# A change to a kernel

A Trainium2 kernel in raw Bass. Each change is traced through the code before it is run; then its result is given, and at the end why.

## The inputs

From the reference program:

~~~python
D_MODEL = 1024
BATCH = 1
SEQ = 1024
DEPTH = 1
DEC_BATCH = 8
DEC_SEQ = 1
PAST_LEN = 8192
PAGE_SIZE = 128
MLA_HEADS = 8
MLA_NOPE = 64
MLA_ROPE = 32
MLA_VDIM = 64
Q_LORA = 384
KV_LORA = 256
HG_HEADS = 4
HG_DK = 128
HG_DV = 128
HG_CHUNK = 32
MLA_WIDTH = MLA_HEADS * MLA_VDIM
HG_QK = HG_HEADS * HG_DK
HG_WIDTH = HG_HEADS * HG_DV
MIX_WIDTH = MLA_WIDTH + HG_WIDTH
OFF_CKV = Q_LORA
OFF_KR = OFF_CKV + KV_LORA
OFF_HG = OFF_KR + MLA_ROPE
IN_COLS = OFF_HG + 2 * HG_QK + 2 * HG_WIDTH
MEM_TOKENS = 256
MEM_HEADS = 4
MEM_HDIM = 128
D_FF = 2816
CONV_W = 3
Q_BLOCK = 128
ROPE_BASE = 10000.0
EPS = 1e-6
kernel_name = 'hybrid_mla_hgrn2_decode_step'
~~~

The reference program's inputs, by name, type and shape:

~~~text
x_prompt: float32 [1, 1024, 1024]
x_sample: float32 [8, 1, 1024]
mem_prompt: float32 [1, 256, 1024]
cache_ckv: float32 [1, 640, 128, 256]
cache_krope: float32 [1, 640, 128, 32]
page_table: int32 [8, 64]
cache_mem_k: float32 [1, 8, 256, 4, 128]
cache_mem_v: float32 [1, 8, 256, 4, 128]
state_hgrn: float32 [1, 8, 4, 128, 128]
state_conv: float32 [1, 8, 2, 2816]
norm_mix: float32 [1, 1024]
w_in: float32 [1, 1024, 2720]
norm_q: float32 [1, 384]
norm_kv: float32 [1, 256]
w_uq: float32 [1, 384, 8, 96]
w_uk: float32 [1, 256, 8, 64]
w_uv: float32 [1, 256, 8, 64]
hg_lb_raw: float32 [2, 512]
norm_hg: float32 [1, 128]
w_out: float32 [1, 1024, 1024]
norm_memx: float32 [1, 1024]
norm_mem: float32 [1, 1024]
w_mq: float32 [1, 1024, 4, 128]
w_mk: float32 [1, 1024, 4, 128]
w_mv: float32 [1, 1024, 4, 128]
w_mo: float32 [1, 4, 128, 1024]
norm_ffn: float32 [1, 1024]
w_up: float32 [1, 1024, 5632]
conv_w: float32 [1, 3, 2816]
conv_b: float32 [1, 2816]
w_down: float32 [1, 2816, 1024]
norm_final: float32 [1024]
~~~

## The kernel

This version passes the check below. Parts that the changes do not touch are left out, as marked.

~~~python
from contextlib import ExitStack
import numpy as np
import concourse.bass as bass
from concourse import mybir
ALU = mybir.AluOpType
ACT = mybir.ActivationFunctionType
AX = mybir.AxisListType.X
F32 = mybir.dt.float32
F32R = mybir.dt.float32r
I32 = mybir.dt.int32
U32 = mybir.dt.uint32
P = 128
D = 1024
KD = D // P
T = 1024
NT = T // P
NS = 8
TT = T + NS
# ... lines 19 to 27 left out
HG = 4
# ... lines 29 to 38 left out
NF = FF // P
# ... lines 40 to 49 left out
FPARTS = [range(0, 5), range(5, 10), range(10, 14), range(14, 18), range(18, 22)]
FSLOTS = 6
# ... lines 52 to 54 left out
def build_program(nc, i, o):
    ctx = ExitStack()
    with ctx:
# ... lines 58 to 66 left out
        def place(start, end, *items):
            out = []
            for name, shape, dt in items:
                out.append(at(name, shape, dt, start))
                start += (size(shape) + 31) // 32 * 32
            assert start <= end, (items[-1][0], start - end)
            return out
        ident = keep("ident", [P, P])
# ... lines 75 to 86 left out
        small = keep("small", [P, 128])
        idx = keep("idx", [P, GT], I32)
        XT0 = top[0]
        XT = keep("XT", [P, KD, TT])
        W0 = top[0]
# ... lines 92 to 97 left out
        SQ = keep("SQ", [P, TT])
# ... lines 99 to 101 left out
        XH = keep("XH", [P, KD, TT], F32R)
        XL = keep("XL", [P, KD, TT], F32R)
        A1 = B0 = top[0]
        B1 = 229344
        PS = ctx.enter_context(nc.psum_tensor("PS", [P, 8, 512], F32))
        xstage = place(B0, B1, *[(f"xstage{n}", [P, D], F32) for n in range(NT + 1)])
# ... lines 108 to 118 stand in the diff
            B0 + HG * TT * 4, B1, ("cqr", [P, KQ, TT], F32), ("ckvT", [P, KV, TT], F32), ("trig", [P, TT], F32),
            ("cqh", [P, KQ, TT], F32R), ("cql", [P, KQ, TT], F32R))
        R1 = B0 + HG * TT * 4
        Q0 = R1 + KQ * TT * 4
        ckh, ckl0 = place(R1, Q0, ("ckh", [P, KV, TT], F32R), ("ckl0", [P, TT], F32R))
        Pr = place(R1, Q0, *[(f"Pr{n}", [P, T], F32) for n in range(2)])
        PT0, = place(R1 + KV * TT * 4, Q0, ("PT0", [P, NT, P], F32))
        MO, V, PT1 = place(Q0, B1, ("MO", [P, 4, TT], F32), ("V", [P, NT, 512], F32), ("PT1", [P, NT, P], F32))
        V1 = Q0 + 4 * TT * 4
        kro, ckvos = place(V1 + 16384, B1, ("kro", [P, NT + 1, ROPE], F32), ("ckvos", [NS, KVL], F32))
        ckvo, = place(S0, S0 + 2 * 4128, ("ckvo", [P, NT, KVL], F32))
        PTr = [PT0, PT1]
        qT, kT = place(A0, A1, ("qT", [P, H, TT], F32), ("kT", [P, H, TT], F32))
# ... lines 132 to 138 left out
        rc0, rk0, KRT0, KPT0 = place(W0, S0, *page(0), ("KRT0", [P, 512], F32), ("KPT0", [P, 1024], F32))
        rc1, rk1, KRT1, KPT1, KPT2, qlatR, qlat, qr = place(
            XT0, W0, *page(1), ("KRT1", [P, 512], F32), *[(f"KPT{n}", [P, 1024], F32) for n in (1, 2)],
            ("qlatR", [P, 2 * KV * 2, NS, H], F32), ("qlat", [P, KV, NS, H], F32), ("qr", [P, NS, H], F32))
        Oacc, sel32, rc2, rk2, rc3, rk3, KPT3, KPT4 = place(
            A0, A1, ("Oacc", [P, NS, KVL + 4], F32), ("sel32", [P, 32], F32), *page(2), *page(3), *[(f"KPT{n}", [P, 1024], F32) for n in (3, 4)])
        pieces, rk4 = place(R1, Q0, ("pieces", [P, 4, 512], F32), ("rk4", [P, GP, ROPE], F32))
        rc4, Og = place(V1, B1, ("rc4", [P, GP, KVL], F32), ("Og", [P, NG, KVL], F32))
        rc, rk = [rc0, rc1, rc2, rc3, rc4], [rk0, rk1, rk2, rk3, rk4]
        KPT, KRT = [KPT0, KPT1, KPT2, KPT3, KPT4], [KRT0, KRT1]
        wukT = at("wukT", [P, H, KVL], F32, XT0 + (GP * (KVL + ROPE) + 512) * 4)
        Ps = place(S0, S0 + 4128, *[(f"Ps{n}", [P, 512], F32) for n in range(2)])
        PTs = place(S0 + 2 * 4128, S0 + 3 * 4128, *[(f"PTs{n}", [P, 4, P], F32) for n in range(2)])
# ... lines 152 to 188 left out
        def sem(name):
            return ctx.enter_context(nc.semaphore(name))
        psum_full = {"d": sem("dense_full"), "r": sem("rec_full")}
        freed = {n: sem(f"freed_{n}") for n in ("v", "s", "ms", "rv", "rs")}
# ... lines 193 to 201 left out
        sb_in, sb_out, hst_out = sem("sb_in"), sem("sb_out"), sem("hst_out")
# ... lines 203 to 205 left out
        b_new, b_exp, b_nexp, chain_new = [sem(n) for n in ("b_new", "b_exp", "b_nexp", "chain_new")]
        gate_new, g_exp, g_den, g_rec, qk_new = [sem(n) for n in ("gate_new", "g_exp", "g_den", "g_rec", "qk_new")]
# ... lines 208 to 212 left out
        xt_out, xt_back = sem("xt_out"), sem("xt_back")
# ... lines 214 to 230 left out
        uses, nth, last_of = {}, {"d": 0, "r": 0, "v": 0, "s": 0, "ms": 0, "rv": 0, "rs": 0}, {}
# ... lines 232 to 240 left out
        def use_dense(key, by="v"):
# ... lines 242 to 248 left out
        def full(eng, key):
            eng.wait_ge(psum_full[uses[key][5]], uses[key][0])
        def emptied(eng, key):
            eng.wait_ge(freed[uses[key][2]], uses[key][3])
        def bank(key, n=0):
            return PS[:, uses[key][1][n], :]
        def chunks(key, lo=0, hi=P, n=CH):
# ... lines 256 to 322 left out
        def weights(j):
            name, k = jobs[j][0], jobs[j][1]
            if in_last(name):
# ... lines 326 to 328 left out
                home, part = (ring_place[job_no[("a", NF - 1)]] + (c - 4) // 2) % 2, slice(512 * (c % 2), 512 * (c % 2) + 512)
# ... lines 330 to 344 left out
        def use_rec(key, by):
            rec_bank[0] ^= 1
            use(key, [6 + rec_bank[0]], by)
        def plan_recurrence(h):
            use_rec(("tk", h, 0), "rs"), use_rec(("tk", h, 1), "rs")
# ... lines 350 to 363 stand in the diff
            use_rec(("sot", h), "rv")
        for h in range(HG):
            for name in ("f", "g", "q", "i"):
                use_dense((name, h))
                if (name, h) == ("f", 0):
# ... lines 369 to 499 left out
        def load_weight(sp, j):
# ... lines 501 to 504 left out
            for c0, src in jobs[j][2]:
                m = src.shape[-1]
                sp.dma_start(wtile(wraw, j, jobs[j][1])[:, :, c0:c0 + m], src).then_inc(w_in_sem[j % 2], 16)
# ... lines 508 to 529 left out
        def _(sp):
            sp.dma_start(ident[:, :], i["ident"]).then_inc(ident_in, 16)
# ... lines 532 to 539 left out
            sp.dma_start(kept, XT[:, :, :].rearrange("p k t -> p (k t)")).then_inc(xt_out, 16)
            sp.dma_start(o["conv_sample"][0, :, 0], i["state_conv"][0, :, 1]).then_inc(cs_out, 16)
            for j in range(2, len(jobs)):
                load_weight(sp, j)
                if j == job_no[("out", 1)]:
                    full(sp, ("go", GT - 1))
                    sp.wait_ge(xt_out, 16)
                    sp.dma_start(XT[:, :, :].rearrange("p k t -> p (k t)"), kept).then_inc(xt_back, 16)
                if j % 4 == 2 and 4 < j <= 4 * HG + 2:
# ... lines 549 to 552 left out
                    sp.dma_start(SB[:, :, :], i["state_hgrn"][0, :, h].rearrange("b k v -> k b v")).then_inc(sb_in, 16)
# ... lines 554 to 595 left out
        def sequence_values(eng, step, b):
# ... lines 597 to 600 left out
            eng.tensor_tensor(Oacc[:, b, 0:KVL], Og[:, 0, :], Og[:, 1, :], ALU.add).then_inc(seq_o, 1)
        @block.gpsimd
        def _(gp):
            steps = [0]
            def step(ins):
                steps[0] += 1
                ins.then_inc(pstep, 1)
                gp.wait_ge(pstep, steps[0])
# ... lines 609 to 622 left out
            def load_pages(g):
                if g == 0:
                    emptied(gp, "idx")
                    gp.wait_ge(xt_out, 16)
# ... lines 627 to 641 left out
            gp.memset(small[:, 0:32], 1.0).then_inc(ones_set, 1)
# ... lines 643 to 655 left out
        def _(pe):
            def begin(key):
                for by, n in uses[key][4]:
                    pe.wait_ge(freed[by], n)
            def end(ins, stream="d"):
                ins.then_inc(psum_full[stream], 1)
# ... lines 662 to 694 left out
            def turn(key, tiles):
                begin(key)
                at_ = 0
                for tile in tiles:
                    w = tile.shape[0]
                    ins = pe.transpose(bank(key)[0:tile.shape[1], at_:at_ + w], tile, ident[0:w, 0:w])
                    at_ += w
                end(ins, uses[key][5])
# ... lines 703 to 717 left out
            def hg_turn_keys(h, half):
                pe.wait_ge(qk_new, h + 1)
                turn(("tk", h, half), [t2[:, (4 * half + n) * P:(4 * half + n + 1) * P] for n in range(4)])
            def hg_turn_values(h, half):
                emptied(pe, ("i", h))
                turn(("tv", h, half), [v0[:, (4 * half + n) * P:(4 * half + n + 1) * P] for n in range(4)])
            def hg_scores(h, half):
                key = ("a", h, half)
                begin(key)
                for n in range(4):
# ... lines 728 to 755 stand in the diff
                emptied(pe, ("o", h, half))
                turn(("ot", h, half), [AT[:, half, n, :] for n in range(4)])
            def hg_sample_turn(h):
# ... lines 759 to 776 stand in the diff
            def recurrence(h, slot):
                if slot in (0, 1):
                    hg_turn_keys(h, slot)
                elif slot == 2:
                    hg_scores(h, 0)
                elif slot in (3, 4):
# ... lines 783 to 811 stand in the diff
                    dense((name, h), XH, XL, mix_ready, then=lambda t: recurrence(h - 1, 8 * n + t) if h
                          else sample_sums("mix") if (name, t) == ("g", 0) else None)
                    if (name, h) == ("f", 0):
                        prompt_sums("mix")
            for n, name in enumerate((("cq", 0), ("cq", 1), ("cq", 2), ("ckv", 0))):
                dense(name, XH, XL, mix_ready, then=lambda t: recurrence(HG - 1, 8 * n + t))
# ... lines 818 to 829 left out
            for n in range(NT):
                key = ("v", n)
                begin(key)
                for c in range(KV):
                    ins = pe.matmul(bank(key), ckvT[:, c, n * P:n * P + P], wuv[:, c, :], start=(c == 0), stop=(c == KV - 1))
                end(ins)
                if n < 4:
                    turn(("ckvo", 2 * n), [ckvT[:, c, m * P:m * P + P] for m in (2 * n, 2 * n + 1) for c in range(KV)])
                elif n == 4:
                    begin("kro")
                    for m in range(NT):
                        ins = pe.transpose(bank("kro")[:, m * ROPE:m * ROPE + ROPE], trig[96:P, m * P:m * P + P], ident[96:P, 96:P])
                    end(ins)
# ... lines 843 to 877 left out
            def latent_queries(n):
                if n == 8:
                    pe.wait_ge(wuk_in, 16)
                    pe.wait_ge(xt_out, 16)
# ... lines 882 to 913 left out
            def part_scores(g):
# ... lines 915 to 917 left out
                for r in range(4):
                    q4 = slice(32 * r, 32 * r + 32)
                    pe.matmul(PS[0:H, r, :], qr[q4, b, :], kr[q4, :], start=True, stop=False, skip_group_check=True,
                              tile_position=(32 * r, 0))
# ... lines 922 to 1111 left out
            def end_part(cc, c, part):
# ... lines 1113 to 1117 left out
                for f in part:
                    t, slot, first, final = f - FPARTS[last][0], f % FSLOTS, f == FPARTS[last][0], f == NF - 1
# ... lines 1120 to 1155 left out
        def _(act):
            steps = [0]
            def step(ins):
                steps[0] += 1
                ins.then_inc(sstep, 1)
                act.wait_ge(sstep, steps[0])
            def rstd_rows(key, out, width):
# ... lines 1163 to 1170 left out
                act.activation(out, out, ACT.Exp, scale=-0.5).then_inc(freed["s"], 1)
            def rstd_columns(stage, out, width, between=lambda: None):
# ... lines 1173 to 1175 left out
                act.activation(SS[:, 0:T], PS[:, b:b + 2, :].rearrange("p b n -> p (b n)"), ACT.Identity, bias=eps[:, 0:1], scale=1.0 / width).then_inc(freed["s"], 1)
# ... lines 1177 to 1179 left out
                act.activation(SS[:, T:TT], bank(key)[:, 0:NS], ACT.Identity, bias=eps[:, 0:1], scale=1.0 / width).then_inc(freed["s"], 1)
# ... lines 1181 to 1186 left out
            def split_and_square(stage, gain, src, hi, ready, n):
                for k in range(n):
                    ready(k)
                    act.activation(hi[:, k, :], src[:, k, :], ACT.Copy, scale=gains[:, gain + k:gain + k + 1]).then_inc(hi_done, 1)
                    if k:
                        if k > 1:
                            act.wait_ge(ss_done, ss_before[stage] + k - 1)
                        act.activation(SQ[:, 0:src.shape[2]], src[:, k, :], ACT.Square).then_inc(sq_done, 1)
# ... lines 1195 to 1198 left out
            def x_out(n):
# ... lines 1200 to 1202 left out
                act.activation(XT[:, 0:4, n * P:n * P + w], bank(key)[:, 0:4 * w].rearrange("p (k t) -> p k t", k=4),
                               ACT.Copy).then_inc(freed["s"], 1)
# ... lines 1205 to 1222 left out
            for k in range(KD):
# ... lines 1224 to 1228 left out
                act.activation(XH[:, k, :], XT[:, k, :], ACT.Copy, scale=gains[:, k:k + 1]).then_inc(hi_done, 1)
# ... lines 1230 to 1234 left out
            step(act.activation(small[:, 0:rows], small[:, 0:rows], ACT.Identity, bias=eps[:, 0:1], scale=1.0 / D))
            step(act.activation(small[:, 16:16 + rows], small[:, 0:rows], ACT.Ln))
            act.activation(small[:, 16:16 + rows], small[:, 16:16 + rows], ACT.Exp, scale=-0.5).then_inc(rstd_raw, 1)
# ... lines 1238 to 1240 left out
            b = uses["stat_mix"][1][0]
            act.activation(RB1[:, 0:T], PS[:, b:b + 2, :].rearrange("p b n -> p (b n)"), ACT.Copy).then_inc(freed["s"], 1)
            full(act, ("stat_mix", "samples"))
            act.activation(RB1[:, T:TT], bank("stat_mix")[:, 0:NS], ACT.Copy).then_inc(freed["s"], 1)
            def turned_out(h, name, half, dst):
                key = (name, h, half)
                full(act, key)
                act.activation(dst[:, 4 * half:4 * half + 4, :].rearrange("p n v -> p (n v)"), bank(key), ACT.Copy).then_inc(freed["rs"], 1)
# ... lines 1249 to 1257 stand in the diff
                act.wait_ge(o_ms, 2 * h + half + 1)
# ... lines 1259 to 1268 stand in the diff
                act.wait_ge(ready, n)
                step(act.activation(out, den, ACT.Ln))
                act.activation(out, out, ACT.Exp, scale=-1.0).then_inc(done, 1)
            for h in range(HG + 1):
                r, here = h - 1, h < HG
# ... lines 1274 to 1315 stand in the diff
            act.wait_ge(ss_done, ss_before["q"] + 1)
            act.activation(SQ[:, :], cqr[:, 2, :], ACT.Square).then_inc(sq_done, 1)
            act.wait_ge(ss_done, ss_before["q"] + 2)
            emptied(act, ("ckv", 0))
            act.activation(SQ[:, :], ckvT[:, 0, :], ACT.Square).then_inc(kv_sq, 1)
            act.wait_ge(sb_out, 16 * HG)
            act.wait_ge(hst_out, 16 * HG)
# ... lines 1323 to 1326 left out
            for k in range(KQ):
                act.wait_ge(cq_new, k + 1)
                act.activation(cqh[:, k, :], cqr[:, k, :], ACT.Copy, scale=gains[:, 40 + k:41 + k]).then_inc(hi_done, 1)
            def nope_out(p2):
                key = ("un", p2)
                full(act, key)
                act.activation(by3(qT[0:NOPE, 2 * p2, :]), chunks(key, 0, 64), ACT.Copy, scale=SCALE)
                act.activation(by3(qT[0:NOPE, 2 * p2 + 1, :]), chunks(key, 64, P), ACT.Copy, scale=SCALE).then_inc(freed["s"], 1)
            def rope_keys(heads):
                for h in heads:
                    ins = act.activation(kT[NOPE:QK, h, :], trig[96:P, :], ACT.Copy)
                return ins
            def keys_out(p2):
                key = ("uk", p2)
                full(act, key)
                act.activation(by3(kT[0:NOPE, 2 * p2, :]), chunks(key, 0, 64), ACT.Copy)
                act.activation(by3(kT[0:NOPE, 2 * p2 + 1, :]), chunks(key, 64, P), ACT.Copy).then_inc(freed["s"], 1)
# ... lines 1344 to 1347 left out
            for c in range(KV):
                act.wait_ge(kv_new, c + 1)
                act.activation(ckh[:, c, :], ckvT[:, c, :], ACT.Copy).then_inc(kv_hi, 1)
# ... lines 1351 to 1357 left out
            act.activation(kro[:, 0:NT, :].rearrange("p n r -> p (n r)"), bank("kro")[:, 0:NT * ROPE], ACT.Copy).then_inc(freed["s"], 1)
            full(act, "krs")
            act.activation(kro[0:NS, NT, :], bank("krs")[0:NS, 0:ROPE], ACT.Copy).then_inc(freed["s"], 1)
# ... lines 1361 to 1366 left out
            def exp_scores(n, u):
# ... lines 1368 to 1373 left out
                act.activation(Pr[n % 2][:, 0:w], PS[:, b0:b0 + 2, :].rearrange("p b k -> p (b k)")[:, 0:w], ACT.Exp,
                               bias=small[:, 96 + n % 4:97 + n % 4], accum_out=small[:, 100 + n % 4:101 + n % 4]).then_inc(freed["s"], 1)
            def copy_out(key, out, src):
                full(act, key)
                act.activation(out, src, ACT.Copy).then_inc(freed["s"], 1)
# ... lines 1379 to 1381 left out
            for n, u in enumerate(units):
# ... lines 1383 to 1390 left out
                act.activation(PTr[n % 2][:, 0:m, :].rearrange("p m q -> p (m q)"), bank(("pt", u, 0))[:, 0:m * P], ACT.Copy).then_inc(freed["s"], 1)
                if n + 2 < len(units):
                    exp_scores(n + 2, units[n + 2])
                if h % 2:
                    key = ("po", q, h // 2)
                    full(act, key)
                    act.activation(MO[:, h // 2, q * P:q * P + P], bank(key)[:, 0:P], ACT.Copy).then_inc(freed["s"], 1)
                if n in (8, 10):
                    act.wait_ge(xt_out, 16)
# ... lines 1400 to 1404 left out
            def group_exp(g):
# ... lines 1406 to 1408 left out
                act.activation(Ps[g % 2][:, :].rearrange("p (t r c) -> p r t c", t=4, r=4),
                               bank(("ps", g)).rearrange("p (r t c) -> p r t c", t=4, r=4), ACT.Exp, bias=nmax[:, g:g + 1], accum_out=lsum[:, g:g + 1])\
                   .then_inc(freed["s"], 1)
# ... lines 1412 to 1417 left out
            def cat_high(n):
                t = (n + 4) % KD
                src = MO[:, t, :] if t < 4 else HGO[:, t - 4, :]
                act.activation(CHi[:, t, :], src, ACT.Copy).then_inc(cat_hi, 1)
# ... lines 1422 to 1464 left out
            def memory_exp(n):
# ... lines 1466 to 1472 left out
                ins.then_inc(freed["ms"], 1)
            memory_exp(0)
            memory_exp(1)
            def memory_high(n):
                q, hp = munits[n]
                full(act, ("mpo", n))
                act.activation(omh[:, 2 * hp:2 * hp + 2, q * P:q * P + P], bank(("mpo", n))[:, 0:2 * P].rearrange("p (h q) -> p h q", h=2),
                               ACT.Copy).then_inc(om_hi, 1)
            for n in range(len(munits)):
# ... lines 1482 to 1488 left out
                if n == 12:
                    act.wait_ge(s_max, 1)
                    act.activation(scr[0:32, :], bank("sct")[0:32, 0:MT], ACT.Exp, bias=small[0:32, 40:41],
                                   accum_out=small[0:32, 41:42]).then_inc(freed["s"], 1)
            memory_high(len(munits) - 1)
            full(act, "spo")
            act.activation(omh[:, :, T:TT], bank("spo")[:, 0:32].rearrange("p (h b) -> p h b", b=NS), ACT.Copy).then_inc(om_hi, 1)
# ... lines 1496 to 1499 left out
            for f in range(NF):
# ... lines 1501 to 1504 left out
                act.activation(SQ[:, :], SQ[:, :], ACT.Exp, scale=-1.0).then_inc(conv_seed, 1)
                act.wait_ge(act_new, f + 1)
                act.activation(acth[:, f % FSLOTS, :], ct[:, :], ACT.Copy).then_inc(act_hi, 1)
            def end_rows(cc, c):
# ... lines 1509 to 1512 left out
                else:
                    if c > 2:
                        act.wait_ge(end_ss, (KD - 1) * cc + c - 2)
                    act.activation((SQ, RB2)[c % 2][:, a:b], XT[:, c, a:b], ACT.Square).then_inc(end_sq, 1)
                act.activation(XG[:, c, a:b], XT[:, c, a:b], ACT.Copy, scale=gains[:, 32 + c:33 + c]).then_inc(end_xg, 1)
            def end_rstd(cc):
# ... lines 1519 to 1527 left out
                ins.then_inc(freed["s"], 1)
                emptied(act, key)
            def rows_out(n):
# ... lines 1531 to 1535 left out
                act.activation(yst[n % 4][0:w, 0:512], bank(key)[0:w, :], ACT.Copy, scale=small[0:w, n:n + 1]).then_inc(freed["s"], 1)
# ... lines 1537 to 1555 left out
        def _(ve):
            steps = [0]
            def step(ins):
                steps[0] += 1
                ins.then_inc(vstep, 1)
                ve.wait_ge(vstep, steps[0])
            def bc(ap, axis, n):
                shape = list(ap.shape)
                return ap.unsqueeze(axis).broadcast_to(shape[:axis] + [n] + shape[axis:])
            taken = {"v": 0, "rv": 0}
            def take(ins, by="v"):
                taken[by] += 1
                ins.then_inc(freed[by], 1)
            def take_now(ins, by="v"):
                take(ins, by)
                ve.wait_ge(freed[by], taken[by])
# ... lines 1572 to 1578 left out
            for n in range(NT + 1):
                if n == 4:
                    full(ve, "cst")
                    ve.wait_ge(rows_in, 16 * ROWS)
                    ve.tensor_copy(pager[:, :].rearrange("g (a b) -> g a b", b=8), bc(pages[:, :], 2, 8)).then_inc(pg_new, 1)
# ... lines 1584 to 1587 left out
            def split_and_sum(gain, src, hi, lo, n, before=lambda k: None):
                w = src.shape[2]
                for k in range(n):
# ... lines 1591 to 1597 left out
                    if k:
# ... lines 1599 to 1601 left out
                        ve.tensor_tensor(SS[:, 0:w], SS[:, 0:w], SQ[:, 0:w], ALU.add).then_inc(ss_done, 1)
# ... lines 1603 to 1614 left out
            ve.scalar_tensor_tensor(out=r, in0=var, scalar=1.5, in1=r, op0=ALU.add, op1=ALU.mult).then_inc(rstd_new, 1)
# ... lines 1616 to 1618 left out
            ve.tensor_tensor(SS[:, 0:T].rearrange("p (n t) -> p n t", n=NT), bc(ident[:, :], 1, NT), bc(small[:, 16:24], 2, P), ALU.mult).then_inc(ss_done, 1)
# ... lines 1620 to 1627 left out
            step(ve.memset(RM[:, :], 1.0))
            step(ve.memset(RM[:, :].rearrange("p (c t) -> p c t", t=CK)[:, :, 0:1], 0.0))
            raw = [1]
            def refine(key, r, w=TT):
                if (key, "samples") in uses:
# ... lines 1633 to 1639 left out
                ve.scalar_tensor_tensor(out=r, in0=var, scalar=1.5, in1=r, op0=ALU.add, op1=ALU.mult).then_inc(rstd_new, 1)
# ... lines 1641 to 1643 left out
            def scaled(key, out, r):
                full(ve, key)
                take_now(ve.tensor_tensor(by3(out), chunks(key), by3(r), ALU.mult))
            def hg_denominator(h, t, ready, done):
                ve.wait_ge(ready, h + 1)
                ve.tensor_scalar(t[:, :], t[:, :], EMAX, 1.0, ALU.min, ALU.add).then_inc(done, 1)
            def negative_reciprocal(den, seed):
                step(ve.tensor_tensor(den[:, :], den[:, :], seed[:, :], ALU.mult))
                return ve.scalar_tensor_tensor(out=den[:, :], in0=den[:, :], scalar=2.0, in1=seed[:, :], op0=ALU.subtract, op1=ALU.mult)
            def hg_forget(h):
                ve.wait_ge(f_rec, h + 1)
                negative_reciprocal(t0, t1).then_inc(f_sig, 1)
            def hg_inputs(h):
                ve.wait_ge(f_new, h + 1)
                step(ve.tensor_scalar(t1[:, :], t0[:, :], -1.0, 1.0, ALU.mult, ALU.add))
                ve.tensor_copy(rows_of(h)[:, 0:NS], t1[:, T:TT])
# ... lines 1660 to 1666 stand in the diff
            def hg_sums(h):
                ve.wait_ge(f_log, h + 1)
                for c in range(0, T, P):
                    ins = ve.tensor_tensor_scan(t0[:, c:c + P], RM[:, :], t2[:, c:c + P], 0.0, ALU.mult, ALU.add)
                ins.then_inc(b_new, 1)
            def hg_keys(h):
                q = tq[h % 2]
                ve.wait_ge(b_exp, h + 1)
                ve.tensor_tensor(q[:, 0:T], q[:, 0:T], t2[:, 0:T], ALU.mult)
                step(ve.tensor_copy(dec[:, :], t2[:, 0:T].rearrange("p (c t) -> p c t", t=CK)[:, :, CK - 1]))
                ve.wait_ge(b_nexp, h + 1)
                step(ve.tensor_tensor(t1[:, 0:T], t1[:, 0:T], t0[:, 0:T], ALU.mult))
                ve.tensor_tensor(t2[:, 0:T].rearrange("p (c t) -> p c t", t=CK), t1[:, 0:T].rearrange("p (c t) -> p c t", t=CK),
                                 bc(dec[:, :], 2, CK), ALU.mult).then_inc(qk_new, 1)
            def hg_scores(h, half):
                key = ("a", h, half)
                step(ve.memset(AT[:, half, :, :], 0.0))
# ... lines 1684 to 1704 stand in the diff
            def hg_mean_square(h, half):
                ve.wait_ge(o_sq, 2 * h + half + 1)
                ve.tensor_reduce(smp[:, 16:20], AT[:, half, :, :], AX, ALU.add).then_inc(o_ms, 1)
            def hg_norm(h, half):
                ve.wait_ge(o_rstd, 2 * h + half + 1)
                take_now(ve.tensor_tensor(AT[:, half, :, :], bank(("o", h, half)).rearrange("p (n v) -> p n v", n=4),
                                          bc(smp[:, 20:24], 2, P), ALU.mult), "rv")
            def hg_gated(h, half):
                key = ("ot", h, half)
                full(ve, key)
                g = HGO[:, h, 512 * half:512 * half + 512]
                take_now(ve.scalar_tensor_tensor(out=g, in0=bank(key), scalar=gains[:, 45:46], in1=g, op0=ALU.mult, op1=ALU.mult), "rv")
# ... lines 1717 to 1724 stand in the diff
                    key = ("sk", h, n)
                    full(ve, key)
                    for b in range(4 * n, 4 * n + 4):
                        ins = ve.scalar_tensor_tensor(out=SB[:, b, :], in0=SB[:, b, :], scalar=rows_of(h)[:, NS + b:NS + b + 1],
                                                      in1=bank(key)[:, (b % 4) * P:(b % 4 + 1) * P], op0=ALU.mult, op1=ALU.add)
                    take(ins, "rv")
            def hg_sample_out(h):
# ... lines 1732 to 1739 stand in the diff
            def hg_sample_norm(h):
                ve.wait_ge(os_rstd, h + 1)
                ve.tensor_scalar(OTMP[0:NS, 0, :], OTMP[0:NS, 0, :], OTMP[0:NS, 2, 1:2], None, ALU.mult).then_inc(os_new, 1)
            def hg_sample_gated(h):
                key = ("sot", h)
                full(ve, key)
                g = HGO[:, h, T:TT]
                take_now(ve.scalar_tensor_tensor(out=g, in0=bank(key)[:, 0:NS], scalar=gains[:, 45:46], in1=g, op0=ALU.mult, op1=ALU.mult), "rv")
            ve.wait_ge(lb_exp, 1)
            step(ve.tensor_tensor(lbt[:, 12:16], lbt[:, 4:8], lbt[:, 8:12], ALU.add))
            step(ve.reciprocal(lbt[:, 12:16], lbt[:, 12:16]))
            step(ve.tensor_tensor(lbt[:, 16:20], lbt[:, 4:8], lbt[:, 12:16], ALU.mult))
            step(ve.tensor_scalar(lbt[:, 20:24], lbt[:, 16:20], 1.0, -1.0, ALU.mult, ALU.add))
            emptied(ve, ("stat_mix", "samples"))
            for h in range(HG + 1):
                r, here = h - 1, h < HG
                if h:
                    scaled(("i", r), v0[:, :], RB1[:, :])
                    hg_scores(r, 0)
                    hg_scores(r, 1)
                if here:
                    scaled(("f", h), t0[:, :], RB1[:, :])
                    ve.tensor_copy(smp[:, 0:1], t0[:, 0:1]).then_inc(f_raw, 1)
                    hg_denominator(h, t0, f_exp, f_den)
# ... lines 1764 to 1807 stand in the diff
                ve.wait_ge(sq_done, base + k + 1)
                if k > 1:
                    ve.wait_ge(ss_done, added[0])
                added[0] += 1
                ve.tensor_tensor(SS[:, :], SS[:, :], SQ[:, :], ALU.add).then_inc(ss_done, 1)
# ... lines 1813 to 1823 left out
            ve.tensor_tensor(SS[:, :], SS[:, :], SQ[:, :], ALU.add).then_inc(kv_sum, 1)
# ... lines 1825 to 1828 left out
            take_now(ve.tensor_tensor(by3(cqr[96:P, 2, :]), chunks("kr", 96, P), by3(trig[32:64, :]), ALU.mult))
            step(ve.tensor_tensor(trig[96:P, :], trig[96:P, :], cqr[96:P, 2, :], ALU.add))
# ... lines 1831 to 1874 left out
            def softmax_scale(n, u):
# ... lines 1876 to 1878 left out
                ve.tensor_scalar(Pr[n % 2][:, 0:w], Pr[n % 2][:, 0:w], small[:, 104 + n % 4:105 + n % 4], None, ALU.mult).then_inc(p_new, 1)
# ... lines 1880 to 1940 left out
            def sequence_total(b):
                ve.wait_ge(seq_wd, b + 1)
                step(ve.tensor_tensor(lprod, lsum[:, NG * b:NG * b + NG], wgt, ALU.mult))
                ve.tensor_reduce(Oacc[:, b, KVL:KVL + 1], lprod, AX, ALU.add).then_inc(seq_l, 1)
            emptied(ve, ("S", units[-1]))
            ve.memset(PS[:, 0:4, :], 0.0).then_inc(part_zero, 1)
# ... lines 1947 to 1966 left out
            ve.tensor_copy(expd.rearrange("p (j h) -> p j h", j=4), bc(nMx, 1, 4)).then_inc(c_diff, 1)
            ve.tensor_tensor(wnew[:, 0:H], snew, nMx[:, 0:H], ALU.add).then_inc(c_new, 1)
# ... lines 1969 to 1984 left out
            ve.tensor_tensor(selW, bc(selF[:, NS - 1, :], 1, NG), bc(wgt, 2, 32), ALU.mult).then_inc(sel_new, 1)
# ... lines 1986 to 1990 left out
            ve.wait_ge(freed["v"], taken["v"])
# ... lines 1992 to 2004 left out
            def residual(name):
                def add(k):
# ... lines 2007 to 2036 left out
            ve.tensor_copy(small[0:NS, 44:45], QS[0:NS, 0:1]).then_inc(qs_set, 1)
            def memory_max(n):
                full(ve, ("ms", n))
                c = 2 * (n % 4)
                ve.tensor_reduce(small[:, c:c + 2], bank(("ms", n)).rearrange("p (h m) -> p h m", h=2), AX, ALU.max, negate=True).then_inc(m_max, 1)
            memory_max(0)
            memory_max(1)
            def memory_scale(n):
# ... lines 2045 to 2047 left out
                ve.tensor_tensor(Pm[n % 2][:, :, :], Pm[n % 2][:, :, :], bc(small[:, 16 + c:18 + c], 2, MT), ALU.mult).then_inc(m_new, 1)
# ... lines 2049 to 2054 left out
            for n in range(len(munits)):
# ... lines 2056 to 2059 left out
                if n in sample_at:
                    b = sample_at[n]
                    ve.wait_ge(prod_new, b + 1)
                    ve.tensor_reduce(sc[:, :, MH * b:MH * b + MH], sK[b % 3][:, :, :].rearrange("p t (h e) -> p t h e", h=MH), AX, ALU.add).then_inc(prod_done, 1)
                elif n == 12:
                    full(ve, "sct")
                    ve.tensor_reduce(small[0:32, 40:41], bank("sct")[0:32, 0:MT], AX, ALU.max, negate=True).then_inc(s_max, 1)
                elif n == 13:
                    emptied(ve, "sct")
                    step(ve.reciprocal(small[0:32, 42:43], small[0:32, 41:42]))
                    ve.tensor_scalar(scr[0:32, :], scr[0:32, :], small[0:32, 42:43], None, ALU.mult).then_inc(s_new2, 1)
# ... lines 2071 to 2119 left out
            def end_sum(cc, c):
# ... lines 2121 to 2124 left out
                ve.tensor_tensor(SS[:, a:b], SS[:, a:b], (SQ, RB2)[c % 2][:, a:b], ALU.add).then_inc(end_ss, 1)
# ... lines 2126 to 2153 left out
    half = ROPE // 2
# ... lines 2155 to 2173 left out
    ins, outs = {}, {}
    for name, a in arrays.items():
        ins[name] = nc.dram_tensor(f"in_{name}_dram", a.shape, mybir.dt.from_np(a.dtype), kind="ExternalInput").ap()
# ... lines 2177 to 2181 left out
~~~

## The check

Each version is built for the chip and then run in the instruction-level simulator with its race detector on. The run must end, and the outputs must be finite and agree with the reference within bounds. A version can fail by a data race, a semaphore race, a deadlock, NaN or inf, wrong values, a read of memory that it has not written, or a refusal by the build. The simulator fills memory that was never written with NaN and refuses most reads of bytes that still belong to an earlier tile. The race detector takes semaphore waits and drains, with what follows from them, as order. Queue order serves between TensorE's matmuls and transposes, except in the row-tile case below; on another engine it does not order a compute instruction's write after an earlier compute instruction's read, whatever the distance. It also counts as data races, when nothing orders them, two engines on one PSUM bank and 32-partition quadrant, reads included; two matmuls from different row tiles of one tiling mode into one bank and quadrant; and two Pool instructions in which different Q7 cores both read or both write the same 16 partitions, the cores being counted from each operand's start partition. A wait on an engine's compute instruction covers its earlier compute instructions. Most reads of SBUF or PSUM bytes last written under another tensor's name are refused, padding included.

## Change 1, to the kernel above

~~~diff
--- before.py
+++ after.py
@@ -108,11 +108,12 @@
         crow, cvrow, scrow, pages, pager = place(B0 + (NT + 1) * 4096, B1, ("crow", [54, P], F32), ("cvrow", [88, P], F32), ("scrow", [16, FF], F32),
                                                  ("pages", [GT, GP], I32), ("pager", [GT, P], F32))
         HGO, t1, v0, vtok = place(B0, B1, ("HGO", [P, HG, TT], F32), ("t1", [P, TT], F32), ("v0", [P, TT], F32), ("vtok", [P, NT, P], F32))
-        t0, tqa, t2, ketok, U, Sst, AT, RM = place(
+        t0, tqa, t2, ketok, U0, AT, RM = place(
             B0 + (HG + 3) * TT * 4, B1, *[(n, [P, TT], F32) for n in ("t0", "tqa", "t2")], ("ketok", [P, NT, P], F32),
-            ("U", [P, 4, 4, P], F32), ("Sst", [P, 17, P], F32), ("AT", [P, 2, 4, P], F32), ("RM", [P, P], F32))
+            ("U0", [P, 4, 4, P], F32), ("AT", [P, 2, 4, P], F32), ("RM", [P, P], F32))
         lbt, dec, smp = place(atail_at, atail_at + NF * 40, ("lbt", [P, 24], F32), ("dec", [P, 32], F32), ("smp", [P, 64], F32))
-        tq = [tqa, SQ]
+        Sst, U1, gseed = place(XT0, W0, ("Sst", [P, 33, P], F32), ("U1", [P, 4, 4, P], F32), ("gseed", [P, TT], F32))
+        tq, U = [tqa, SQ], [U0, U1]
         SB = at("SB", [P, NS, P], F32, S0 + 4128)
         OTMP = at("OTMP", [P, NS, P], F32, S0 + 3 * 4128)
         (cqr, ckvT, trig, cqh, cql) = place(
@@ -350,14 +351,13 @@
             use_rec(("a", h, 0), "rv")
             use_rec(("tv", h, 0), "rs"), use_rec(("tv", h, 1), "rs")
             use_rec(("a", h, 1), "rv")
-            for c in range(4):
-                use_rec(("u", h, 0, c), "rs")
+            for half in range(2):
+                for c in range(4):
+                    use_rec(("u", h, half, c), "rs")
             use_rec(("ts", h), "rv")
+            use_rec(("o", h, 0), "rv")
+            use_rec(("ot", h, 0), "rv")
             use_rec(("sk", h, 0), "rv"), use_rec(("sk", h, 1), "rv")
-            use_rec(("o", h, 0), "rv")
-            use_rec(("u", h, 1, 0), "rs"), use_rec(("u", h, 1, 1), "rs")
-            use_rec(("ot", h, 0), "rv")
-            use_rec(("u", h, 1, 2), "rs"), use_rec(("u", h, 1, 3), "rs")
             use_rec(("so", h, 0), "rv"), use_rec(("so", h, 1), "rv")
             use_rec(("o", h, 1), "rv")
             use_rec(("ot", h, 1), "rv")
@@ -728,28 +728,31 @@
                     s = slice((4 * half + n) * P, (4 * half + n + 1) * P)
                     ins = pe.matmul(bank(key)[:, n * P:n * P + P], t1[:, s], tq[h % 2][:, s], start=True, stop=True)
                 end(ins, "r")
-            def hg_update(h, half, c):
-                key = ("u", h, half, c)
+            def hg_updates(h, half, c0):
                 emptied(pe, ("tk", h, half))
                 emptied(pe, ("tv", h, half))
-                begin(key)
-                r = slice(32 * c, 32 * c + 32)
+                for c in (c0, c0 + 1):
+                    begin(("u", h, half, c))
                 for n in range(4):
-                    ins = pe.matmul(bank(key)[:, n * P:n * P + P], ketok[r, 4 * half + n, :], vtok[r, 4 * half + n, :],
-                                    start=True, stop=True, tile_position=(32 * c, 0))
-                end(ins, "r")
+                    for c in (c0, c0 + 1):
+                        key, r = ("u", h, half, c), slice(32 * c, 32 * c + 32)
+                        ins = pe.matmul(bank(key)[:, n * P:n * P + P], ketok[r, 4 * half + n, :], vtok[r, 4 * half + n, :],
+                                        start=True, stop=True, tile_position=(32 * c, 0))
+                        if n == 3:
+                            end(ins, "r")
             def hg_out(h, half):
                 key = ("o", h, half)
                 begin(key)
                 emptied(pe, ("a", h, half))
                 pe.wait_ge(chain_new, 2 * h + half + 1)
                 for n in range(4):
+                    pe.matmul(bank(key)[:, n * P:n * P + P], AT[:, half, n, :], vtok[:, 4 * half + n, :], start=(n == 0), stop=False,
+                              skip_group_check=True)
+                for n in range(4):
                     c0 = n * P
-                    pe.matmul(bank(key)[:, c0:c0 + P], AT[:, half, n, :], vtok[:, 4 * half + n, :], start=True, stop=False,
-                              skip_group_check=True)
                     for c in range(4):
                         q = tq[h % 2][:, (4 * half + n) * P + CK * c:(4 * half + n) * P + CK * (c + 1)]
-                        ins = pe.matmul(PS[32 * c:32 * c + 32, uses[key][1][0], c0:c0 + P], q, Sst[:, 4 * n + c, :],
+                        ins = pe.matmul(PS[32 * c:32 * c + 32, uses[key][1][0], c0:c0 + P], q, Sst[:, 16 * half + 4 * n + c, :],
                                         start=False, stop=(c == 3), skip_group_check=True)
                 end(ins, "r")
             def hg_turn_out(h, half):
@@ -759,18 +762,19 @@
                 begin(("ts", h))
                 pe.transpose(bank(("ts", h))[0:NS, 0:P], rows_of(h)[:, 0:NS], ident[:, :])
                 end(pe.transpose(bank(("ts", h))[0:NS, P:2 * P], v0[:, T:TT], ident[:, :]), "r")
-            def hg_sample_update(h, n):
-                key = ("sk", h, n)
+            def hg_sample_update(h):
                 emptied(pe, ("ts", h))
-                begin(key)
-                end(pe.matmul(bank(key), small[0:NS, :], OTMP[0:NS, 4 * n:4 * n + 4, :].rearrange("p b v -> p (b v)"),
-                              start=True, stop=True), "r")
-            def hg_sample_out(h, n):
-                key = ("so", h, n)
-                emptied(pe, ("sk", h, n))
-                begin(key)
-                end(pe.matmul(bank(key)[0:NS, :], tq[h % 2][:, T:TT], SB[:, 4 * n:4 * n + 4, :].rearrange("p b v -> p (b v)"),
-                              start=True, stop=True), "r")
+                begin(("sk", h, 0)), begin(("sk", h, 1))
+                for n in range(2):
+                    r = slice(32 * n, 32 * n + NS)
+                    end(pe.matmul(bank(("sk", h, n)), small[r, :], OTMP[r, 4 * n:4 * n + 4, :].rearrange("p b v -> p (b v)"),
+                                  start=True, stop=True, tile_position=(32 * n, 0)), "r")
+            def hg_sample_out(h):
+                emptied(pe, ("sk", h, 1))
+                begin(("so", h, 0)), begin(("so", h, 1))
+                for n in range(2):
+                    end(pe.matmul(bank(("so", h, n))[32 * n:32 * n + NS, :], tq[h % 2][:, T:TT],
+                                  SB[:, 4 * n:4 * n + 4, :].rearrange("p b v -> p (b v)"), start=True, stop=True), "r")
             def hg_sample_turn_out(h):
                 pe.wait_ge(os_new, h + 1)
                 turn(("sot", h), [OTMP[0:NS, 0, :]])
@@ -783,29 +787,25 @@
                     hg_turn_values(h, slot - 3)
                 elif slot == 5:
                     hg_scores(h, 1)
-                elif slot in (6, 7, 8, 9):
-                    hg_update(h, 0, slot - 6)
-                elif slot == 10:
+                elif slot in (6, 8):
+                    hg_updates(h, 0, slot - 6)
+                elif slot in (10, 12):
+                    hg_updates(h, 1, slot - 10)
+                elif slot == 13:
                     hg_sample_turn(h)
-                elif slot in (11, 12):
-                    hg_sample_update(h, slot - 11)
                 elif slot == 14:
                     hg_out(h, 0)
-                elif slot == 15:
-                    hg_update(h, 1, 0)
-                elif slot == 17:
-                    hg_update(h, 1, 1)
-                elif slot == 18:
+                elif slot == 19:
                     hg_turn_out(h, 0)
-                elif slot in (19, 20):
-                    hg_update(h, 1, slot - 17)
-                elif slot in (21, 22):
-                    hg_sample_out(h, slot - 21)
-                elif slot == 24:
+                elif slot == 21:
+                    hg_sample_update(h)
+                elif slot == 23:
+                    hg_sample_out(h)
+                elif slot == 26:
                     hg_out(h, 1)
-                elif slot == 27:
+                elif slot == 30:
                     hg_turn_out(h, 1)
-                elif slot == 29:
+                elif slot == 31:
                     hg_sample_turn_out(h)
             for h in range(HG):
                 for n, name in enumerate(("f", "g", "q", "i")):
@@ -1249,9 +1249,9 @@
             def update_out(h, half, c):
                 key = ("u", h, half, c)
                 full(act, key)
-                if h or half:
-                    act.wait_ge(chain_new, 2 * h + half)
-                act.activation(U[:, c, :, :].rearrange("p n v -> p (n v)"), bank(key), ACT.Copy).then_inc(freed["rs"], 1)
+                if h:
+                    act.wait_ge(chain_new, 2 * (h - 1) + half + 1)
+                act.activation(U[half][:, c, :, :].rearrange("p n v -> p (n v)"), bank(key), ACT.Copy).then_inc(freed["rs"], 1)
             def o_squares(h, half):
                 full(act, ("o", h, half))
                 act.activation(AT[:, half, :, :].rearrange("p n v -> p (n v)"), bank(("o", h, half)), ACT.Square).then_inc(o_sq, 1)
@@ -1259,10 +1259,11 @@
                 rstd(smp[:, 20:24], smp[:, 16:20], DK, o_rstd)
             def states_out(h):
                 act.wait_ge(chain_new, 2 * h + 2)
-                act.dma_start(o["hgrn_prompt"][0, 0, h], Sst[:, 16, :]).then_inc(hst_out, 16)
+                act.dma_start(o["hgrn_prompt"][0, 0, h], Sst[:, 32, :]).then_inc(hst_out, 16)
             def sample_state_out(h):
                 emptied(act, ("sk", h, 1))
                 act.dma_start(o["hgrn_sample"][0, :, h].rearrange("b k v -> k b v"), SB[:, :, :]).then_inc(sb_out, 16)
+            def sample_rstd(h):
                 act.wait_ge(os_ms, h + 1)
                 rstd(OTMP[0:NS, 2, 1:2], OTMP[0:NS, 2, 0:1], DK, os_rstd)
             def reciprocal_seed(out, den, ready, done, n):
@@ -1274,42 +1275,42 @@
                 if h:
                     turned_out(r, "tk", 0, ketok), turned_out(r, "tk", 1, ketok)
                     turned_out(r, "tv", 0, vtok), turned_out(r, "tv", 1, vtok)
-                    update_out(r, 0, 0), update_out(r, 0, 1), update_out(r, 0, 2)
+                    update_out(r, 0, 0), update_out(r, 0, 1)
                 if here:
                     act.wait_ge(f_raw, h + 1)
                     act.activation(t0[:, :], t0[:, :], ACT.Exp, scale=-1.0).then_inc(f_exp, 1)
                 if h:
-                    update_out(r, 0, 3)
+                    update_out(r, 0, 2), update_out(r, 0, 3)
                 if here:
                     if h:
                         full(act, ("a", r, 1))
                     reciprocal_seed(t1[:, :], t0[:, :], f_den, f_rec, h + 1)
                 if h:
-                    o_squares(r, 0)
+                    for c in range(4):
+                        update_out(r, 1, c)
                 if here:
                     act.wait_ge(f_sig, h + 1)
                     act.activation(t0[:, :], t0[:, :], ACT.Identity, bias=lbt[:, 16 + h:17 + h], scale=lbt[:, 20 + h:21 + h]).then_inc(f_new, 1)
-                if h:
-                    update_out(r, 1, 0), update_out(r, 1, 1)
-                if here:
                     act.wait_ge(f_new, h + 1)
                     act.activation(t2[:, 0:T], t0[:, 0:T], ACT.Ln).then_inc(f_log, 1)
+                if h:
+                    o_squares(r, 0)
+                    states_out(r)
+                if here:
                     act.wait_ge(g_raw, h + 1)
                     act.activation(v0[:, :], HGO[:, h, :], ACT.Exp, scale=-1.0).then_inc(g_exp, 1)
+                    if not h:
+                        act.wait_ge(xt_out, 16)
+                    reciprocal_seed(gseed[:, :], v0[:, :], g_den, g_rec, h + 1)
                 if h:
-                    update_out(r, 1, 2), update_out(r, 1, 3)
+                    sample_state_out(r)
                 if here:
                     act.wait_ge(b_new, h + 1)
                     act.activation(t2[:, 0:T], t0[:, 0:T], ACT.Exp).then_inc(b_exp, 1)
                     act.activation(t0[:, 0:T], t0[:, 0:T], ACT.Exp, scale=-1.0).then_inc(b_nexp, 1)
                 if h:
+                    sample_rstd(r)
                     o_squares(r, 1)
-                    states_out(r)
-                    sample_state_out(r)
-                if here:
-                    if h:
-                        full(act, ("o", r, 1))
-                    reciprocal_seed(tq[(h + 1) % 2][:, :], v0[:, :], g_den, g_rec, h + 1)
             emptied(act, ("sot", HG - 1))
             act.activation(SS[:, :], cqr[:, 0, :], ACT.Square).then_inc(sq_done, 1)
             act.activation(SQ[:, :], cqr[:, 1, :], ACT.Square).then_inc(sq_done, 1)
@@ -1660,7 +1661,7 @@
                 step(ve.tensor_copy(rows_of(h)[:, NS:2 * NS], t0[:, T:TT]))
             def hg_gate(h):
                 ve.wait_ge(g_rec, h + 1)
-                step(negative_reciprocal(v0, tq[(h + 1) % 2]))
+                step(negative_reciprocal(v0, gseed))
                 g = HGO[:, h, :]
                 ve.scalar_tensor_tensor(out=g, in0=g, scalar=-1.0, in1=v0[:, :], op0=ALU.mult, op1=ALU.mult).then_inc(gate_new, 1)
                 ve.wait_ge(gate_new, h + 1)
@@ -1684,21 +1685,20 @@
                 full(ve, key)
                 take(ve.copy_predicated(AT[:, half, :, :], bc(hmask[:, :], 1, 4), bank(key).rearrange("p (n t) -> p n t", n=4)), "rv")
             def hg_chain(h, half):
-                if half:
-                    full(ve, ("o", h, 0))
-                    step(ve.tensor_copy(Sst[:, 0, :], Sst[:, 16, :]))
-                else:
+                if not half:
                     if h:
                         full(ve, ("o", h - 1, 1))
                         ve.wait_ge(hst_out, 16 * h)
+                    else:
+                        ve.wait_ge(xt_out, 16)
                     step(ve.memset(Sst[:, 0, :], 0.0))
                 emptied(ve, ("u", h, half, 3))
                 for n in range(4):
                     for c in range(4):
-                        k = 4 * n + c
-                        ins = ve.scalar_tensor_tensor(out=Sst[:, k + 1, :], in0=Sst[:, k, :], scalar=dec[:, 16 * half + k:16 * half + k + 1],
-                                                      in1=U[:, c, n, :], op0=ALU.mult, op1=ALU.add)
-                        if k < 15:
+                        k = 16 * half + 4 * n + c
+                        ins = ve.scalar_tensor_tensor(out=Sst[:, k + 1, :], in0=Sst[:, k, :], scalar=dec[:, k:k + 1],
+                                                      in1=U[half][:, c, n, :], op0=ALU.mult, op1=ALU.add)
+                        if k % 16 < 15:
                             step(ins)
                 ins.then_inc(chain_new, 1)
                 ve.wait_ge(chain_new, 2 * h + half + 1)
@@ -1717,8 +1717,12 @@
             def hg_sample_rows(h):
                 key = ("ts", h)
                 full(ve, key)
-                ve.tensor_copy(small[0:NS, :], bank(key)[0:NS, 0:P])
-                take_now(ve.tensor_tensor(OTMP[0:NS, :, :], bc(bank(key)[0:NS, P:2 * P], 1, NS), bc(ident[0:NS, 0:NS], 2, P), ALU.mult), "rv")
+                for n in range(2):
+                    r = slice(32 * n, 32 * n + NS)
+                    ve.tensor_copy(small[r, :], bank(key)[0:NS, 0:P])
+                    ins = ve.tensor_tensor(OTMP[r, 4 * n:4 * n + 4, :], bc(bank(key)[0:NS, P:2 * P], 1, 4),
+                                           bc(ident[0:NS, 4 * n:4 * n + 4], 2, P), ALU.mult)
+                take_now(ins, "rv")
             def hg_sample_states(h):
                 ve.wait_ge(sb_in, 16 * (h + 1))
                 for n in range(2):
@@ -1732,8 +1736,8 @@
                 for n in range(2):
                     key = ("so", h, n)
                     full(ve, key)
-                    take_now(ve.tensor_tensor(OTMP[32:32 + NS, 4 * n:4 * n + 4, :], bank(key)[0:NS, :].rearrange("p (b v) -> p b v", b=4),
-                                              bc(ident[0:NS, 4 * n:4 * n + 4], 2, P), ALU.mult), "rv")
+                    take_now(ve.tensor_tensor(OTMP[32:32 + NS, 4 * n:4 * n + 4, :], bank(key)[32 * n:32 * n + NS, :].rearrange("p (b v) -> p b v", b=4),
+                                              bc(ident[32 * n:32 * n + NS, 36 * n:36 * n + 4], 2, P), ALU.mult), "rv")
                 step(ve.tensor_reduce(OTMP[0:NS, 0, :], OTMP[32:32 + NS, :, :].rearrange("p b v -> p v b"), AX, ALU.add))
                 step(ve.tensor_tensor(OTMP[0:NS, 1, :], OTMP[0:NS, 0, :], OTMP[0:NS, 0, :], ALU.mult))
                 ve.tensor_reduce(OTMP[0:NS, 2, 0:1], OTMP[0:NS, 1, :], AX, ALU.add).then_inc(os_ms, 1)
@@ -1764,44 +1768,45 @@
                 else:
                     scaled(("cq", 0), cqr[:, 0, :], RB1[:, :])
                 if h:
-                    hg_sample_rows(r)
                     hg_chain(r, 0)
-                    hg_sample_states(r)
                 if here:
                     hg_forget(h)
                 if h:
+                    hg_chain(r, 1)
                     hg_mean_square(r, 0)
+                    hg_sample_rows(r)
                     hg_norm(r, 0)
                 if here:
                     hg_inputs(h)
+                if h:
+                    hg_gated(r, 0)
+                if here:
                     scaled(("g", h), HGO[:, h, :], RB1[:, :])
                     ve.tensor_copy(smp[:, 1:2], HGO[:, h, 0:1]).then_inc(g_raw, 1)
                 else:
                     scaled(("cq", 1), cqr[:, 1, :], RB1[:, :])
                 if h:
-                    hg_gated(r, 0)
+                    hg_sample_states(r)
                 if here:
                     hg_denominator(h, v0, g_exp, g_den)
                     hg_sums(h)
                 if h:
-                    hg_chain(r, 1)
                     hg_sample_out(r)
-                    hg_mean_square(r, 1)
                 if here:
                     scaled(("q", h), tq[h % 2][:, :], RB1[:, :])
                 else:
                     scaled(("cq", 2), cqr[:, 2, :], RB1[:, :])
                 if h:
+                    hg_sample_norm(r)
+                    hg_mean_square(r, 1)
                     hg_norm(r, 1)
-                    hg_sample_norm(r)
                 if here:
                     hg_keys(h)
                 if h:
                     hg_gated(r, 1)
+                    hg_sample_gated(r)
                 if here:
                     hg_gate(h)
-                if h:
-                    hg_sample_gated(r)
             base = split_no[0]
             split_no[0] += KQ
             for k in range(1, KQ):
~~~

### Trace

1. The diff, hunk by hunk.
 - Placement: `Sst` grows from 17 to 33 blocks and moves with new `U1` and `gseed` to `XT0..W0`. `U` becomes `U0`, and `AT` and `RM` move lower.
 - Plan: all eight `u` keys now precede `ts`, then come `o0`, `ot0`, `sk`, `so`, `o1`, `ot1`, `sot`, on banks 6 and 7.
 - PE: paired `hg_updates`; in `hg_out`, the four `AT` products come first, with `start=(n == 0)` and 33 states. Sample update is on row tiles 0 and 32, sample output on partitions 0 and 32. The slot table changes.
 - ACT: `update_out` waits, `states_out` from block 32, `sample_rstd` split off, seed in `gseed`, new order.
 - VE: `hg_gate`, `hg_chain`, `hg_sample_rows`, `hg_sample_out`, and a new order in the main loop.

2. Space at `XT0`. `Sst` is 33·512 = 16896 bytes, `U1` 8192, `gseed` 4128, together 29216. `XT` has 8·1032·4 = 33024. It fits.

3. Do the counts on the shared streams match the plan?
 - Stream `rv` in the plan: a0, a1, ts, o0, ot0, sk0, sk1, so0, so1, o1, ot1, sot. VE takes scores 0 and 1, rows, norm 0, gated 0, states (two), sample out (two), norm 1, gated 1, sample gated. Equal.
 - Stream `rs`: tk0, tk1, tv0, tv1, u00..u03, u10..u13; ACT issues the same.
 - PE slots 0-5, 6, 8, 10, 12, 13, 14, 19, 21, 23, 26, 30, 31 give the plan's order.
 - A head still uses 24 keys, so bank parity repeats.

4. Do the paired updates put two row tiles into one bank? With tk0 on bank A, u00 is on A, u01 on B, u02 on A, u03 on B. Slot 6 holds tiles 0 and 32 on different banks. At slot 8, `begin` for u02 waits for u00's `freed["rs"]`, and u03 for u01. Sample update has sk0 on B and sk1 on A. No bank has two row tiles open.

5. Is `start=(n == 0)` right in `hg_out`? The Trainium skill's PSUM page says a first matmul clears the bits of the bank in the quadrants written, and later ones overwrite where the bit is clear. The n=0 product writes 128 partitions and clears all four quadrants. Products n=1..3 overwrite their own columns, and the sixteen state products then add. With `start=True` on each, the earlier columns' bits would have been lost; the line avoids that.

6. Sample path. `hg_sample_rows` writes `small[32:40, :]` and `OTMP[32:40, 4:8, :]`; both operands of the n=1 matmul start at partition 32, as `tile_position=(32, 0)` needs. Output n=1 lies on partitions 32..39. The mask `ident[32:40, 36:40]` is one where 32+b = 36+j, so b = 4+j, the wanted sample. Its SBUF input and PSUM input both start at 32. Values agree.

7. State chain. For half 1, k runs 16..31, `dec[:, k:k + 1]` covers 0..31, and the result is `Sst[:, 32, :]`, which `states_out` stores. `hg_out` half 1 reads 16..31, the states before each chunk. For head r > 0 the memset of block 0 waits for `full(o, h-1, 1)` and `hst_out` 16·h. `U[half]` is rewritten after `chain_new` 2(h-1)+half+1, the same half's previous chain. All closed.

8. The XT area. The first VE write waits for `xt_out`; ACT's first `gseed` write does as well, and comes behind `g_raw`, hence behind VE's earlier reads. Later tenants must follow the last use of their bytes (`rk1` the last state DMA); the waits of their loads are left out, so nothing is concluded.

9. Is there a cycle? Stage h, r = h-1: `scaled(("f", h))` needs slots up to 7, which need a1 and the values already taken. Chain 1 needs slot 12, whose banks only ACT frees. `hg_mean_square(r, 0)` needs ACT past `f_sig`, and `hg_forget` precedes it. `hg_gated(r, 0)` needs slot 19, inside the third dense product. The bank lists of `use_dense` are left out; three banks per product over banks 0..5 would give that product the banks of the first, already scaled. States need slot 21 and sample out needs slot 23, both within that product. The printed lines show no cycle.

10. Aliases of the last stage, h = HG = 4, r = 3. `cqr` starts at `B0 + HG * TT * 4` = B0+16512. `t1` starts there too, `v0` at B0+20640, `vtok` at B0+24768. So `cqr[:, 0]` is `t1`, `cqr[:, 1]` is `v0`, and `cqr[:, 2]` is B0+24768..28896, covering all 4096 bytes of `vtok`. Each VE write of `cqr` has to follow the last PE read beneath it.
 - `cqr[:, 0]` over `t1`: VE has done `full` on a1 in `hg_scores(r, 1)`. Closed.
 - `cqr[:, 1]` over `v0`: `hg_sample_rows(3)` did `full(ve, ("ts", 3))`, and `hg_gated(3, 0)` followed. Closed.
 - `cqr[:, 2]` over `vtok`: the last readers are the products `AT[:, half, n, :], vtok[:, 4 * half + n, :]` of `hg_out(3, 1)`.

11. Where is that read? `elif slot == 26: hg_out(h, 1)`, with slots 24..31 inside `("ckv", 0)`, after the cq2 product (16..23). VE's order is now `hg_sample_out(r)`, `scaled(("cq", 2), cqr[:, 2, :], RB1[:, :])`, `hg_sample_norm(r)`, `hg_mean_square(r, 1)`. The latest PE progress VE knows at the write is `full` on so1 (slot 23) and on cq2. Neither covers slot 26. The removed order had `hg_mean_square(r, 1)` before the cq2 scaling; its `ve.wait_ge(o_sq, 2 * h + half + 1)` came from ACT after `full(act, ("o", h, 1))`, so it covered this read. That cover left with the move.

12. Could PE be ordered the other way? Before slot 26 `hg_out` waits on so0 freed, a1 freed and `chain_new` 8; all three are signalled before the cq2 scaling. Even a wait for that scaling would not help, since `vtok` would then hold cq values. For heads r = 0..2 the place has `scaled(("q", h), tq[h % 2][:, :], ...)`, the other parity's buffer, so only the last stage is hit.

13. Nature of the fault. VE writes 1032 floats per partition over bytes that PE still has to read, with nothing between them. If the write lands first, the read also meets bytes last written as `cqr`; if it lands midway, values are wrong. The missing order is the cause under every timing.

14. Weighing. Plan counts, bits, chain indices and sample masks hold. The certain fault is the VE write of `cqr[:, 2, :]` against the PE read of `vtok` in `hg_out(3, 1)`. The forecast is a data race in SBUF; a refused read under the other name is the second possibility, with the same cause.

Verdict before the run: it fails with a data race (chance of passing: 4 in 100).

### Result

The version failed with a data race.

~~~text
RaceCondition: Single-core race (core 0)
WRITE(cqr_109) without proper synchronization with prior op READ(vtok_93) which is PE instruction #1915, but this WRITE is only synchronized with PE instructions through #1887.
Prior Instruction I-4048 :  PE Matmult wait:S[chain_new]>=8 out=[dt.float32@PS_set+3072:[[4096, 128], [1, 128]]] in=[dt.float32@vtok_93_set+512:[[1024, 128], [1, 128]], dt.float32@AT_99_set+512:[[1024, 128], [1, 128]]] start_tensor_calc=True stop_tensor_calc=False tile_size=(128, 128) tile_position=(0, 0) 
Current Instruction I-19313 : DVE TensorTensor wait:S[dense_full]>=42 out=[dt.float32@cqr_109_set+2064:[[3096, 128], [1, 1032]]] in=[dt.float32@PS_set+1536:[[4096, 128], [512, 3], [1, 344]], dt.float32@RB1_70_set:[[1032, 128], [1, 1032]]] op=AluOpType.mult  update:S[freed_v]++1
~~~

## Trying a fix

Steps 10 to 13 found it. The DVE write of cqr_109 at element 2064 is `cqr[:, 2, :]`; PE #1915, half 1's `AT` product reading vtok_93 in `hg_out(3, 1)`, lies beyond #1887, the PE progress that write knows. A wait on `("o", r, 1)` supplies the order.

~~~diff
--- before.py
+++ after.py
@@ -1796,4 +1796,5 @@
                     scaled(("q", h), tq[h % 2][:, :], RB1[:, :])
                 else:
+                    full(ve, ("o", r, 1))
                     scaled(("cq", 2), cqr[:, 2, :], RB1[:, :])
                 if h:
~~~

The count of `("o", 3, 1)` comes with the last matmul of `hg_out(3, 1)`, so it covers all its `vtok` reads. PE reaches slot 26 without the cq2 scaling, if products alternate between two bank sets as is likely; the earlier order waited inside the same product, so a deadlock is unlikely. No count or space changes. The main risk is a hidden race where `rc1`, `rk1` or `wukT` reuse `XT0`, whose load waits are left out. Chance of passing: 77 in 100.

The patched version passed the check.

The run confirms that the wait on `("o", r, 1)` closes the race and brings neither a deadlock nor the feared fault at `XT0`; the patched version was not run on a chip. It cures the fault and keeps the new placement and order. It gives up the overlap of the cq2 scaling with `hg_out(3, 1)`, state products included. The forecast's bank rotation and loads into `XT0` rested on left-out lines.

## Why change 1 failed

The deciding rule is the check's: a write must be ordered after an earlier read of the same bytes on another engine, by semaphore waits or drains and what follows from them. Before the change that order came from the wait in `hg_mean_square(r, 1)`: `o_sq` came from ACT's square, issued after `full(act, ("o", h, half))`, and stood before the scaling. The Trainium skill's architecture page says engines run in parallel and synchronize only through semaphores, so a chip could be harmed too: PE can multiply cq values in place of `vtok`.

The trace in hindsight. The forecast was right. Steps 10 to 12 decided it: the overlap in bytes, slot 26 against slot 23, and the lost `o_sq` cover. Step 8 left the later tenants of the XT area open, and step 9 assumed the dense bank rotation from left-out lines. The message's `PS_set+1536` puts cq2 on banks 3 to 5, which agrees with that assumption. The patched version keeps the new placement and slot table and passes, so the check finds no fault in either. The second possibility in step 14, a read under the other name, had the same cause and is gone with it.

To carry over. When a change reorders one engine's steps, check for each step moved later whether its wait was what protected memory that the steps now ahead of it overwrite, above all in the last trip, where aliased buffers change owner.
